# A change to a kernel

A Trainium2 kernel in Tile for eight cores. Each change is traced through the code before it is run; then its result is given, and at the end why.

## The inputs

From the reference program:

~~~python
D_MODEL = 1024
BATCH = 1
SEQ = 512
DEPTH = 2
CHUNK = 64
Q_BLOCK = 128
EPS = 1e-6
SSD_HEAD_DIM = 64
SSD_WIDTH = D_MODEL // 2
SSD_HEADS = SSD_WIDTH // SSD_HEAD_DIM
SSD_GROUPS = 2
SSD_STATE = 64
CONV_WIDTH = 4
XBC_WIDTH = SSD_WIDTH + 2 * SSD_GROUPS * SSD_STATE
POOL_WINDOWS = (2, 4, 8, 16)
POOL_GROUPS = len(POOL_WINDOWS)
POOL_WIDTH = D_MODEL // 4
POOL_GROUP_DIM = POOL_WIDTH // POOL_GROUPS
SB_HEAD_DIM = 64
SB_WIDTH = D_MODEL // 4
SB_HEADS = SB_WIDTH // SB_HEAD_DIM
MIX_WIDTH = SSD_WIDTH + POOL_WIDTH + SB_WIDTH
IN_WIDTH = SSD_WIDTH + XBC_WIDTH + SSD_HEADS + POOL_WIDTH + 3 * SB_WIDTH
PEER_HEADS = 8
PEER_TOPK = 16
N_KEYS = 128
N_EXPERTS = N_KEYS * N_KEYS
PEER_QDIM = 256
PEER_HALF = PEER_QDIM // 2
PEER_BLOCK = 128
kernel_name = "hybrid_ssd_pool_stickbreak_peer"
_drawn_inputs = setup_float32
def setup_float32(seed: int = 0):
    key = jax.random.key(0)
    ks = jax.random.split(key, 22)
    L, D = DEPTH, D_MODEL
    f32 = jnp.float32
    nrm = jax.random.normal
    dt0 = jnp.exp(jax.random.uniform(ks[9], (L, SSD_HEADS), f32,
                                     float(np.log(1e-3)), float(np.log(1e-1))))
    return {
        'x': nrm(ks[0], (BATCH, SEQ, D), f32),
        'c': nrm(ks[1], (BATCH, D), f32),
        'ada_w': nrm(ks[2], (L, D, 6 * D), f32) * (0.5 * D ** -0.5),
        'ada_b': nrm(ks[3], (L, 6 * D), f32) * 0.01,
        'mix_norm_g': 1.0 + 0.05 * nrm(ks[4], (L, D), f32),
        'ffn_norm_g': 1.0 + 0.05 * nrm(ks[5], (L, D), f32),
        'w_in': nrm(ks[6], (L, D, IN_WIDTH), f32) * D ** -0.5,
        'conv_w': nrm(ks[7], (L, CONV_WIDTH, XBC_WIDTH), f32) * CONV_WIDTH ** -0.5,
        'conv_b': nrm(ks[8], (L, XBC_WIDTH), f32) * 0.01,
        'dt_bias': dt0 + jnp.log(-jnp.expm1(-dt0)),
        'a_log': jnp.log(jax.random.uniform(ks[10], (L, SSD_HEADS), f32, 1.0, 16.0)),
        'd_skip': 1.0 + 0.05 * nrm(ks[11], (L, SSD_HEADS), f32),
        'ssd_norm_g': 1.0 + 0.05 * nrm(ks[12], (L, SSD_WIDTH), f32),
        'pool_w': nrm(ks[13], (L, POOL_GROUPS, POOL_GROUP_DIM, POOL_GROUP_DIM), f32) * POOL_GROUP_DIM ** -0.5,
        'pool_scale': 1.0 + 0.1 * nrm(ks[14], (L, POOL_WIDTH), f32),
        'w_out': nrm(ks[15], (L, MIX_WIDTH, D), f32) * MIX_WIDTH ** -0.5,
        'peer_wq': nrm(ks[16], (L, D, PEER_HEADS * PEER_QDIM), f32) * D ** -0.5,
        'peer_keys': nrm(ks[17], (L, PEER_HEADS, 2, N_KEYS, PEER_HALF), f32) * PEER_HALF ** -0.5,
        'peer_u': nrm(ks[18], (L, N_EXPERTS, D), f32) * D ** -0.5,
        'peer_v': nrm(ks[19], (L, N_EXPERTS, D), f32),
        'final_norm_g': 1.0 + 0.05 * nrm(ks[20], (D,), f32),
    }
def setup_float32(seed=0):
    import zlib
    import numpy as np
    out = dict(_drawn_inputs(seed))
    spreads = {}
    factors = {'conv_b': 3.489}
    for name, (base, spread) in spreads.items():
        noise = np.random.default_rng([zlib.crc32(name.encode()), seed]).standard_normal(out[name].shape)
        drawn = base * np.exp(spread * noise) if base else spread * noise
        out[name] = jnp.asarray(drawn.astype(out[name].dtype))
    for name, factor in factors.items():
        out[name] = (out[name] * factor).astype(out[name].dtype)
    return out
def setup_inputs():
    return {k: jnp.asarray(v).astype(jnp.bfloat16) for k, v in setup_float32(0).items()}
~~~

## The kernel

This version passes the check below. Parts that the changes do not touch are left out, as marked.

~~~python
import ml_dtypes
import numpy as np
from concourse import bass, mybir
BF = mybir.dt.bfloat16
F32 = mybir.dt.float32
F16 = mybir.dt.float16
I32 = mybir.dt.int32
AF = mybir.ActivationFunctionType
ALU = mybir.AluOpType
AX = mybir.AxisListType
RG = [list(range(8))]
ALL = ("core_a", "core_b", "hbm")
EPS = 1e-6
NL = 2
WC = 482
# ... lines 16 to 52 left out
def kernel(tc, ins, outs, dbg=None):
    nc = tc.nc
    V, A, P, T, S = nc.vector, nc.scalar, nc.gpsimd, nc.tensor, nc.sync
# ... lines 56 to 71 left out
    with ExitStack() as es:
        es.enter_context(tc.manual_schedule(engines={ET.PE, ET.Activation, ET.DVE, ET.Pool, ET.SP}))
        cp = es.enter_context(tc.sbuf_pool(name="cst", bufs=1))
        wp = es.enter_context(tc.sbuf_pool(name="wts", bufs=1))
        up = es.enter_context(tc.sbuf_pool(name="ust", bufs=6))
        sp = es.enter_context(tc.sbuf_pool(name="act", bufs=1))
        s2 = es.enter_context(tc.sbuf_pool(name="act2", bufs=2))
        pp = es.enter_context(tc.psum_pool(name="ps", bufs=8))
        def bank(shape, dt=F32, name="b"):
            return pp.tile(shape, dt, name=name, tag="b")
        c_col = cp.tile([128, 1], BF, name="c_col")
        S.dma_start(out=c_col[:], in_=ins["c"][:, :].rearrange("o p -> p o"))
        cb = cp.tile([128, 1280], F16, name="cb")
# ... lines 85 to 87 left out
        st2 = cp.tile([96, 128], BF, name="st2")
        A.dma_start(out=st2[:], in_=ins["ada_b"][:, :].rearrange("l (k p) -> (l k) p", p=128))
        st1 = cp.tile([40, 128], BF, name="st1")
        P.dma_start(out=st1[0:16, :], in_=ins["mix_norm_g"][:, :].rearrange("l (k p) -> (l k) p", p=128))
        P.dma_start(out=st1[16:32, :], in_=ins["ffn_norm_g"][:, :].rearrange("l (k p) -> (l k) p", p=128))
        P.dma_start(out=st1[32:40, :], in_=ins["final_norm_g"][:].rearrange("(k p) -> k p", p=128))
# ... lines 94 to 104 left out
        def u_load(l, n=1, g=False):
            for _ in range(n):
                j = nld[l]
                if j >= 16:
                    return
                nld[l] += 1
                un = up.tile([128, 1024], BF, name="un")
                if g:
                    gate(un[0:1, 0:1])
                S.dma_start(out=un[:], in_=ins["peer_u"][l, 128 * j : 128 * j + 128, :])
                ust[l, j] = un
        epst = cp.tile([128, 1], F32, name="epst")
        V.memset(epst[:], EPS)
        ones1 = cp.tile([128, 128], F16, name="ones1")
        V.memset(ones1[:], 1.0)
        cond = cp.tile([128, 1], BF, name="cond")
        A.activation(cond[:], c_col[:], AF.Silu)
        tw = cp.tile([128, 1], F32, name="tw")
        def sqrt_table():
            A.activation(tw[:], epst[:], AF.Sqrt)
        sqrt_table()
        hd = cp.tile([128, 3, NL], BF, name="hd")
        for n, nm in enumerate(("dt_bias", "a_log", "d_skip")):
            A.dma_start(out=hd[:, n, :], in_=ins[nm][:, :].rearrange("l o -> o l").partition_broadcast(128))
        mod = cp.tile([128, NL, 48], F32, name="mod")
        adab = cp.tile([128, 96], F32, name="adab")
        identb = cp.tile([128, 128], BF, name="identb")
        V.tensor_copy(identb[:], cb[:, 0:128])
        def mod_mm(t, cnt, o):
            pm = bank([128, cnt])
            for j in range(cnt):
                T.matmul(pm[:, j : j + 1], lhsT=t[:, o + 128 * j : o + 128 * j + 128], rhs=cond[:], start=True, stop=True)
            sb = cp.tile([128, 48], F32, name="modp")
            V.tensor_copy(sb[:, 0:cnt], pm[:])
            rc = cp.tile([128, 8 * 48], F32, name="modr")
# ... lines 140 to 142 left out
        def mod_fin(rv, dst, bsl, cnt):
            red = cp.tile([128, 48], F32, name="modd")
            V.tensor_reduce(red[:, 0:cnt], rv.rearrange("p r f -> p f r"), axis=AX.X, op=ALU.add)
            V.tensor_add(dst, red[:, 0:cnt], adab[:, bsl])
        rva = mod_mm(ada0, 16, 0)
        pb = bank([128, 96], BF)
        T.transpose(pb[:], st2[:], identb[0:96, 0:96])
        V.tensor_copy(adab[:], pb[:])
        pg = bank([128, 40], BF)
        T.transpose(pg[:], st1[:], identb[0:40, 0:40])
        gv = cp.tile([128, 40], F32, name="gv")
        V.tensor_copy(gv[:], pg[:])
        def gate(t):
            P.memset(t, 0.0)
        cs1 = cp.tile([10, 128], BF, name="cs1")
        cs2 = cp.tile([10, 128], BF, name="cs2")
        V.memset(cs2[:], 0.0)
        cw = ins["conv_w"][:, :, :].rearrange("l k c -> (l k) c")
        cbias = ins["conv_b"]
        S.dma_start(out=cs1[0:8, 0:64], in_=cw[:, bass.ds(pid * 64, 64)])
        S.dma_start(out=cs1[8:10, 0:64], in_=cbias[:, bass.ds(pid * 64, 64)])
        S.dma_start(out=cs1[0:8, 64:128], in_=cw[:, bass.ds((pid // 4) * 64 + 512, 64)])
        S.dma_start(out=cs1[8:10, 64:128], in_=cbias[:, bass.ds((pid // 4) * 64 + 512, 64)])
        S.dma_start(out=cs2[0:8, 64:128], in_=cw[:, bass.ds((pid // 4) * 64 + 640, 64)])
        S.dma_start(out=cs2[8:10, 64:128], in_=cbias[:, bass.ds((pid // 4) * 64 + 640, 64)])
        pband = cp.tile([128, 2, 144], BF, name="pband")
        S.dma_start(out=pband[:], in_=pool_d[bass.ds(pid // 2, 1), :, :].rearrange("o p (k t) -> (o p) k t", k=2))
        cf = cp.tile([128, 256], F32, name="cf")
        psc = cp.tile([128, NL], BF, name="psc")
        pw = cp.tile([64, NL, 32], BF, name="pw")
        st3 = cp.tile([16, 64], BF, name="st3")
        kn = [cp.tile([128, 2, 128], BF, name=f"kn{l}") for l in range(NL)]
# ... lines 175 to 183 left out
        def fill(l, engs):
            for e in engs:
                j = ntr[l]
                if j >= 16:
                    return
                ntr[l] += 1
                un = ust.pop((l, j))
                pu = bank([128, 8, 128], BF)
                for k in range(8):
                    T.transpose(pu[:, k, :], un[:, 128 * k : 128 * k + 128], identb[:])
                dst = UT[:, :, 128 * j : 128 * j + 128]
                if e == "V":
                    V.tensor_copy(dst, pu[:])
                else:
                    A.copy(dst, pu[:])
        vts = [None, None]
        nv = [0, 0]
        def v_alloc(l):
            vts[l] = wp.tile([128, 16, 1024], BF, name=f"vt{l}", tag="vt")
        def v_load(l, n=1):
            if vts[l] is None:
                return
            for _ in range(n):
                j = nv[l]
                if j >= 16:
                    return
                nv[l] += 1
                S.dma_start(out=vts[l][:, j, :], in_=ins["peer_v"][l, 128 * j : 128 * j + 128, :])
        wo = [None, None]
        wq = [None, None]
        def load_wo(l):
            t = wo[l] = wp.tile([128, 8, 1024], BF, name=f"wo{l}", tag="wo")
            gate(t[0:1, 0, 0:1])
# ... lines 217 to 227 left out
        px = bank([128, 8, 64], BF)
        for k in range(8):
            T.transpose(px[:, k, :], x_own[:, 128 * k : 128 * k + 128], identb[0:64, 0:64])
        xT = cp.tile([128, 8, 64], F32, name="xT")
        sq = sp.tile([128, 8, 64], F16, name="sq")
        A.activation(sq[:], px[:], AF.Square)
        V.tensor_copy(xT[:], px[:])
        psn0 = bank([128, 64])
        for k in range(8):
            T.matmul(psn0[:], lhsT=ones1[:], rhs=sq[:, k, :], start=(k == 0), stop=(k == 7))
        def bcn(a, n=8, t=64):
            return a.unsqueeze(2).to_broadcast([128, n, t])
        TS = [slice(0, 32), slice(32, 64), slice(0, 64)]
        def rstd(psn, t=64):
            sd = sp.tile([128, 64], F32, name="sd")
            A.activation(sd[:, 0:t], psn[:], AF.Sqrt, scale=1.0 / 1024, bias=epst[:])
            rs = sp.tile([128, 64], F32, name="rs")
            V.reciprocal(rs[:, 0:t], sd[:, 0:t])
            return rs
        xa = sp.tile([128, 8, 64], F32, name="xa")
        xh = sp.tile([128, 8, 64], F16, name="xh")
        def xa_part(a, m0, m1, h=2):
            t = 64 if h == 2 else 32
            P.tensor_mul(xa[:, m0:m1, TS[h]], xT[:, m0:m1, TS[h]], bcn(a[:, m0:m1], m1 - m0, t))
        sd0 = sp.tile([128, 64], F32, name="sd")
        A.activation(sd0[:], psn0[:], AF.Sqrt, scale=1.0 / 1024, bias=epst[:])
        wl = []
        SEGS = [(0, 64, 512, 1), (64, 64, 1024, 4), (128, 64, 0, 1), (192, 64, 1152, 4), (256, 64, 1544, 2), (320, 64, 1800, 2), (384, 64, 1288, 2), (448, 32, 2056, 1), (480, 1, 1280, 1), (481, 1, 1280, 1)]
        def win_exchange(l, tag, engs):
            r = win_raw[l]
            ws = (sp if tag == "act" else wp).tile([128, 8, WC], BF, name="ws", tag=tag)
            for (o, n, src, rep), e in zip(SEGS, engs):
                if rep == 1:
                    d, s_ = ws[:, :, o : o + n], r[:, src : src + 8 * n].rearrange("p (s n) -> p s n", n=n)
                else:
                    d = ws[:, :, o : o + n].rearrange("p (s b) n -> p s b n", b=rep)
                    s_ = r[:, src : src + (8 // rep) * n].rearrange("p (s n) -> p s n", n=n).unsqueeze(2).to_broadcast([128, 8 // rep, rep, n])
                if e == "V":
                    V.tensor_copy(d, s_)
                elif e == "A":
                    A.copy(d, s_)
                else:
                    P.tensor_copy(d, s_)
            wl.append(wp.tile([128, 8, WC], BF, name=f"wl{l}", tag="wl"))
            a2a(wl[l][:], ws[:], "w")
        win_exchange(0, "act", "VVAAVVPPPP")
        rs0 = sp.tile([128, 64], F32, name="rs")
        V.reciprocal(rs0[:], sd0[:])
        for h, E in enumerate((V, P)):
            E.tensor_mul(xa[:, :, TS[h]], xT[:, :, TS[h]], rs0[:, TS[h]].unsqueeze(1).to_broadcast([128, 8, 32]))
        AB = {}
        def ab(l, w, gcol, shs, scs):
            a = cp.tile([128, 8], F32, name=f"A{l}{w}")
            V.scalar_tensor_tensor(a[:], mod[:, l, scs : scs + 8], 1.0, gv[:, gcol : gcol + 8], op0=ALU.add, op1=ALU.mult)
# ... lines 282 to 284 left out
        hf_cur = [None]
        def hf_dst(h):
            if hf_cur[0] is None:
                hf_cur[0] = sp.tile([128, 2, 8, 256], F16, name="hf")
            return hf_cur[0][:, h].rearrange("p k (r t) -> p k r t", r=8)
        def hk_done():
            t = hf_cur[0]
            hf_cur[0] = None
            return [t[:, :, k, :] for k in range(8)]
        def scale_half(h, l, w, rs, mode=None):
            hb = sp.tile([128, 8, 32], F16, name=f"hb{h}")
            a, sh = AB[l, w]
            E = P if mode == "P" else V
            if mode is None:
                V.tensor_mul(xa[:, :, TS[h]], xa[:, :, TS[h]], rs.unsqueeze(1).to_broadcast([128, 8, 32]))
            else:
                E.tensor_mul(xa[:, :, TS[h]], xa[:, :, TS[h]], bcn(a[:], 8, 32))
            E.tensor_add(hb[:], xa[:, :, TS[h]], bcn(sh, 8, 32))
            return hb
        def norm_half(l, w, psn, h):
            rs = rstd(psn, 32)
            hb = scale_half(h, l, w, rs[:, 0:32])
            coll(hf_dst(h), hb[:], "repeat", "R p k t -> S p k R t")
        def norm_gather(l, w, psn, first=False):
            if first:
                hbs = [scale_half(h, l, w, None, "V") for h in range(2)]
            else:
                rs = rstd(psn)
                hbs = [scale_half(h, l, w, rs[:, TS[h]]) for h in range(2)]
            ds = [hf_dst(h) for h in range(2)]
            with tc.collective(replica_groups=RG, shared_outs=ds, sems=2) as cc:
                incs = [cc.remote_dma_broadcast_einops(ds[h], hbs[h][:], remote_sem=cc.sems[h], repeat="R p k t -> S p k R t") for h in range(2)]
                for h in range(2):
                    cc.wait_inc(cc.sems[h], incs[h], acquire=[ds[h]])
            return hk_done()
        hk = norm_gather(0, 0, None, True)
        gate(cb[0:1, 128:129])
        S.dma_start(out=cb[:, 128:1280], in_=bfc_d[:, 128:1280])
        S.dma_start(out=cf[:], in_=fc_d[:, :])
        S.dma_start(out=psc[64:96, :], in_=ins["pool_scale"][:, :].rearrange("l d -> d l"))
        S.dma_start(out=pw[:], in_=ins["pool_w"][:, 0, :, :].rearrange("l c d -> c l d"))
        S.dma_start(out=st3[:], in_=ins["ssd_norm_g"][:, :].rearrange("l (k p) -> (l k) p", p=64))
        for l in range(NL):
            S.dma_start(out=kn[l][:], in_=ins["peer_keys"][l, 0, :, :, :].rearrange("i k d -> k i d"))
        gate(ada0[0:1, 2048:2049])
        for o in range(2048, 6144, 1024):
            S.dma_start(out=ada0[:, o : o + 1024], in_=ins["ada_w"][0, :, o : o + 1024])
# ... lines 332 to 346 stand in the diff
                for j in range(4):
                    V.tensor_scalar(dg[:, h, j, :], ident, cv[:, h, 4 * l + j : 4 * l + j + 1], None, op0=ALU.mult)
            return dg
        dg0 = mk_dg(0)
        ssg = cp.tile([64, 16], F32, name="ssg")
        hdf = cp.tile([128, 3, NL], F32, name="hdf")
        V.tensor_copy(hdf[:], hd[:])
        aneg = cp.tile([128, NL], F32, name="aneg")
        A.activation(aneg[:], hdf[:, 1, :], AF.Exp)
        V.tensor_scalar_mul(aneg[:], aneg[:], -1.0)
        dsk = cp.tile([64, NL, 64], F16, name="dsk")
        for l in range(NL):
            V.tensor_scalar(dsk[:, l, :], ident[0:64, 0:64], hdf[0:64, 2, l : l + 1], None, op0=ALU.mult)
        pcol = cp.tile([128, NL], F32, name="pcol")
        V.tensor_copy(pcol[64:96, :], psc[64:96, :])
        kT = cp.tile([128, NL, 2, 128], F16, name="kT")
        iota8 = cp.tile([128, 128, 8], F16, name="iota8")
# ... lines 364 to 396 stand in the diff
            dAb, Ed = EA[:, 0].rearrange("p a b -> p (a b)").bitcast(F16).rearrange("p (z a b) -> p z a b", z=2, a=4), EA[:, 1]
# ... lines 398 to 406 stand in the diff
            zs = []
            for i in range(4):
                z = bank([128, wd[i]])
# ... lines 410 to 437 stand in the diff
                for d in range(1, 4):
                    T.matmul(pac[:, d:4], lhsT=triext[:, 128:256], rhs=hl[:, z, 0 : 4 - d], start=False, stop=(z == 1 and d == 3), skip_group_check=True)
            Ac = sp.tile([128, 2, 4], F32, name="Ac")
            V.tensor_copy(Ac[:, 0, :], pac[:])
            V.tensor_scalar_mul(Ac[:, 1, :], pac[:], -1.0)
            pab = bank([128, 512])
            for t in range(4):
                for z in range(2):
                    T.matmul(pab[:, 128 * t : 512], lhsT=dAb[:, z, t, :], rhs=triext[:, 0 : 512 - 128 * t], start=(t == 0 and z == 0), stop=(t == 3 and z == 1), skip_group_check=True)
            for i in range(4):
                V.scalar_tensor_tensor(Ed[:, i, :], pab[:, 128 * i : 128 * i + 128], Ac[:, 0, i : i + 1], ssdmask, op0=ALU.subtract, op1=ALU.min)
            ysend = sp.tile([128, 512], F16, name="ysend")
            for i in range(4):
                z = zs[i]
                T.matmul(z[:, 0:128], lhsT=ident, rhs=maskneg, start=False, stop=False, skip_group_check=True)
# ... lines 453 to 467 stand in the diff
            xdt = sp.tile([128, 4, 64], F16, name="xdt")
            V.tensor_mul(xdt[:], ptr[:], dt[:].unsqueeze(2).to_broadcast([128, 4, 64]))
            for i in range(4):
# ... lines 471 to 485 stand in the diff
                (r_,) = cc.sems
                n = 0
                for h in range(2):
                    n += cc.remote_dma_broadcast_einops(yr[:, :, TS[h]], ysend[:, 256 * h : 256 * h + 256].rearrange("p (s t) -> p s t", s=8), remote_sem=r_, rearrange="R p S t -> S p R t")
# ... lines 490 to 497 stand in the diff
            A.activation(sq[:, m0:m1, TS[h]], xT[:, m0:m1, TS[h]], AF.Square)
            if isinstance(a, tuple):
                xa_part(AB[a][0], m0, m1, h)
            else:
                P.tensor_mul(xh[:, m0:m1, TS[h]], xT[:, m0:m1, TS[h]], bcn(a[:, m0:m1], m1 - m0, 32))
        def ones_mm(psn, m0, m1, h=2):
            for k in range(m0, m1):
                T.matmul(psn[:], lhsT=onesb, rhs=sq[:, k, TS[h]], start=(k == 0), stop=(k == 7), skip_group_check=True)
        def fin_mm(psn, pf, m0, m1, h):
            for k in range(m0, m1):
# ... lines 508 to 515 stand in the diff
            for g in range(2):
                for j in range(4):
                    T.matmul(pn[:, g, :], lhsT=onesb[0:64, 0:64], rhs=ysq[:, 4 * g + j, :], start=(j == 0), stop=(j == 3))
# ... lines 519 to 526 stand in the diff
            for q in range(4):
                pw_ = bank([128, 2, 64])
                for m in range(2):
                    for c in range(8):
                        T.matmul(pw_[:, m, :], lhsT=wo[l][:, c, 256 * q + 128 * m : 256 * q + 128 * m + 128], rhs=yr[:, c, :], start=(c == 0), stop=(c == 7))
                resid(pw_[:], l, 16, 2 * q, 2 * q + 2, a)
                if q > 1:
                    ones_mm(psn, 2 * q - 4, 2 * q - 2)
            ones_mm(psn, 4, 6)
            ones_mm(psn, 6, 8)
            return psn
        RECT = [(0, 1, 16, 0), (1, 2, 8, 16), (2, 4, 5, 24), (4, 8, 3, 34), (8, 16, 1, 46)]
        NCAND = 54
        def ffn(l, hk, vt, a_next, early, vpre, vend):
            qT = sp.tile([128, 2, 512], F16, name="qT", tag="qy")
            pq = [bank([128, 512]), bank([128, 512])]
            for h in range(2):
                hs = slice(256 * h, 256 * h + 256)
                for i in range(2):
                    for k in range(8):
                        T.matmul(pq[i][:, hs], lhsT=wq[l][:, k, 128 * i : 128 * i + 128], rhs=hk[k][:, h, :], start=(k == 0), stop=(k == 7), skip_group_check=True)
            A.copy(qT[:, 0, :], pq[0][:])
            V.tensor_copy(qT[:, 1, :], pq[1][:])
            act = sp.tile([128, 16, 512], F16, name="act")
            up_ = {}
            def U(j, half=None):
                if half != 1:
                    up_[j] = bank([128, 512])
                for k in range(8) if half is None else range(4 * half, 4 * half + 4):
                    T.matmul(up_[j][:].rearrange("p (h c) -> p h c", h=2), lhsT=UT[:, k, 128 * j : 128 * j + 128], rhs=hk[k], start=(k == 0), stop=(k == 7), skip_group_check=True)
                if half != 0:
                    A.activation(act[:, j, :], up_.pop(j)[:], AF.Gelu)
# ... lines 559 to 561 left out
            for h in range(2):
                psc_ = bank([128, 2, 2, 128])
                for t in range(2):
                    for i in range(2):
                        T.matmul(psc_[:, t, i, :], lhsT=qT[:, i, 256 * h + 128 * t : 256 * h + 128 * t + 128], rhs=kT[:, l, i, :], start=True, stop=True)
                V.scalar_tensor_tensor(
# ... lines 568 to 570 left out
                    iota_i.unsqueeze(1).to_broadcast([128, 4, 128]),
# ... lines 572 to 576 left out
            xe = 4 if l == 0 else 5
            for j in range(1, xe):
                U(j)
                early(j)
            for t in range(4):
                scr = [s2.tile([128, 128], F32, name="scr") for _ in range(2)]
# ... lines 583 to 594 left out
            code = sp.tile([128, 4, NCAND], I32, name="code")
            for a0, a1_, nb, o in RECT:
                na = a1_ - a0
                def vw(x, f):
                    return x[:, :, a0:a1_].unsqueeze(3).to_broadcast([128, 4, na, nb]) if f else x[:, :, 0:nb].unsqueeze(2).to_broadcast([128, 4, na, nb])
# ... lines 600 to 604 left out
            V.tensor_sub(cand[:], cand[:], mx[:].unsqueeze(2).to_broadcast([128, 4, NCAND]))
            V.scalar_tensor_tensor(cand[:].bitcast(I32), cand[:].bitcast(I32), -16384, code[:], op0=ALU.bitwise_and, op1=ALU.bitwise_or)
            sel = sp.tile([128, 4, 16], F32, name="sel")
            for t0 in (0, 2):
                scr2 = [s2.tile([128, NCAND], F32, name="scr2") for _ in range(2)]
                for t in range(2):
                    V.max(sel[:, t0 + t, 0:8], cand[:, t0 + t, :])
                for t in range(2):
                    V.match_replace(scr2[t][:], sel[:, t0 + t, 0:8], cand[:, t0 + t, :], -3.0e38)
                for t in range(2):
                    V.max(sel[:, t0 + t, 8:16], scr2[t][:])
            vals = sp.tile([128, 4, 3, 16], F16, name="vals")
            si = sel[:].bitcast(I32)
            ii = sp.tile([128, 4, 2, 16], I32, name="ii")
            ge = sp.tile([128, 4, 16], F32, name="ge")
            A.activation(ge[:], sel[:], AF.Exp)
            V.tensor_scalar(ii[:, :, 0, :], si, 7, 127, op0=ALU.logical_shift_right, op1=ALU.bitwise_and)
            V.tensor_scalar(ii[:, :, 1, :], si, 127, None, op0=ALU.bitwise_and)
            V.tensor_copy(vals[:, :, 0:2, :], ii[:])
            gs = sp.tile([128, 4], F32, name="gs")
            V.tensor_reduce(gs[:], ge[:], axis=AX.X, op=ALU.add)
            V.reciprocal(gs[:], gs[:])
            V.tensor_mul(vals[:, :, 2, :], ge[:], gs[:].unsqueeze(2).to_broadcast([128, 4, 16]))
            U(xe)
            early(xe)
            U(xe + 1, 0)
            pv = bank([48, 4, 128], F16)
            for t in range(4):
                T.transpose(pv[:, t, :], vals[:, t].rearrange("p q e -> p (q e)"), ident)
            U(xe + 1, 1)
            vs = sp.tile([48, 512], F16, name="vs", tag="pooled")
            V.tensor_copy(vs[:], pv[:].rearrange("p t c -> p (t c)"))
            kv = s2.tile([128, 3, 64], F16, name="kv")
            with tc.collective(replica_groups=RG, shared_outs=[kv[:]], sems=1) as cc:
                (r,) = cc.sems
                n = 0
                for q in range(3):
# ... lines 642 to 662 stand in the diff
                    for tt in range(4):
                        t = 4 * h + tt
                        T.matmul(pg_[:, tt, :], lhsT=ob_[:, :, t], rhs=oa[:, :, t], start=True, stop=True)
                    t0 = 8 * (c % 2) + 4 * h
                    A.copy(Gs[:, c // 2, :, :, t0 : t0 + 4].rearrange("p s i t -> p t (s i)"), pg_[:])
                if c % 2:
                    q = c // 2
                    a2a(Gr[:, q].rearrange("p r i t -> p r (i t)"), Gs[:, q].rearrange("p s i t -> p s (i t)"))
                for j in UAFTER[c]:
                    U(j)
            for j in range(14):
                coef(0, j)
            for j in range(16):
                if j >= 14:
                    coef(0, j)
                coef(1, j)
            if dbg:
                dbg(f"kv{l}", kv[:].rearrange("p q t -> p (q t)"))
                dbg(f"coef{l}", act[:, 0, :])
            sqrt_table()
            vpre()
            last = not isinstance(a_next, tuple)
            tick = [0]
            pend = []
            def pump(all_=False):
                while pend and (all_ or pend[0][0] <= tick[0]):
                    pend.pop(0)[1]()
                    if not all_:
                        break
            hst = {}
            def piece(h, m0, m1):
                n = m1 - m0
                hs = slice(256 * h, 256 * h + 256)
                os_ = s2.tile([128, 1024], F16, name="os_")[:, 0 : 256 * n].rearrange("p (s m t) -> p s m t", s=8, m=n)
                orv = s2.tile([128, 1024], F16, name="orv")[:, 0 : 256 * n].rearrange("p (s m t) -> p s m t", s=8, m=n)
                for m in range(m0, m1, 2):
                    pm = bank([128, 2, 256])
                    for mm in range(2):
                        for j in range(16):
                            T.matmul(pm[:, mm, :], lhsT=vt[:, j, 128 * (m + mm) : 128 * (m + mm) + 128], rhs=act[:, j, hs], start=(j == 0), stop=(j == 15), skip_group_check=True)
                        tick[0] += 1
                        if mm == 0:
                            pump()
                    A.copy(os_[:, :, m - m0 : m - m0 + 2, :], pm[:].rearrange("p m (s t) -> p s m t", s=8))
                    if m + 2 < m1:
                        pump()
                a2a(orv.rearrange("p s m t -> p s (m t)"), os_.rearrange("p s m t -> p s (m t)"))
                def red():
                    pr = bank([128, n, 32])
                    for r in range(8):
                        T.matmul(pr[:], lhsT=ident, rhs=orv[:, r, 0:n, :], start=(r == 0), stop=(r == 7))
                    resid(pr[:], l, 40, m0, m1, a_next, h)
                def ones():
                    if m0 == 0:
                        hst[h] = (bank([32, 1]), [bank([32, 4, 128], F16) for _ in range(2)]) if last else (bank([128, 32]),)
                    if last:
                        fin_mm(*hst[h], m0, m1, h)
                    else:
                        ones_mm(hst[h][0], m0, m1, h)
                    if m1 == 8:
                        if last:
                            final_half(h, *hst[h])
                        else:
                            norm_half(*a_next, hst[h][0], h)
                dl = 1 if n == 4 else 0
                pend.append((tick[0] + 1 + dl, red))
                pend.append((tick[0] + 2 + dl, ones))
            for h, m0, m1 in ((0, 0, 4), (0, 4, 8), (1, 0, 4), (1, 4, 6), (1, 6, 8)):
                piece(h, m0, m1)
            while len(pend) > 2:
# ... lines 733 to 738 stand in the diff
            sd = sp.tile([32, 1], F32, name="sdf")
            A.activation(sd[:], psn[:], AF.Sqrt, scale=1.0 / 1024, bias=epst[0:32])
            rs = sp.tile([32, 1], F32, name="rsf")
            V.reciprocal(rs[:], sd[:])
            yo = s2.tile([32, 1024], BF, name="yo", tag="yo")
            V.tensor_scalar(yo[:, 0:512], pf[0][:].rearrange("p k d -> p (k d)"), rs[:], None, op0=ALU.mult)
            A.activation(yo[:, 512:1024], pf[1][:].rearrange("p k d -> p (k d)"), AF.Copy, scale=rs[:])
            fin = wp.tile([32, 2, 8, 512], BF, name=f"fin{h}", tag=("g16", "wo")[h])
            with tc.collective(replica_groups=RG, shared_outs=[fin[:, 0], fin[:, 1]], sems=2) as cc:
                incs = [cc.remote_dma_broadcast_einops(fin[:, q], yo[:, 512 * q : 512 * q + 512], remote_sem=cc.sems[q], repeat="R p f -> S p R f") for q in range(2)]
                for q in range(2):
                    cc.wait_inc(cc.sems[q], incs[q], acquire=[fin[:, q]])
            ov = out[0, 256 * h : 256 * h + 256, :].rearrange("(r p) d -> p r d", p=32)
            for q in range(2):
                (S if q == 0 or h == 0 else A).dma_start(out=ov[:, :, 512 * q : 512 * q + 512], in_=fin[:, q])
        def nop(j=0):
            pass
        rvb, rvc = [], []
        def mid0():
            pass
        def adl1_setup():
            adl1 = wp.tile([128, 8456], BF, name="adl1", tag="g16")
            gate(adl1[0:1, 0:1])
            u_load(0, 3)
            for o in range(0, 6144, 1024):
                S.dma_start(out=adl1[:, o : o + 1024], in_=ins["ada_w"][1, :, o : o + 1024])
            win_raw.append(adl1[:, 6144:8456])
            for o in range(0, 2312, 1156):
# ... lines 767 to 773 stand in the diff
            T.transpose(pg3[:], st3[:], identb[0:16, 0:16])
            V.tensor_copy(ssg[:], pg3[:])
            pk = bank([128, NL, 2, 128], BF)
            for l in range(NL):
                for i in range(2):
# ... lines 779 to 787 stand in the diff
        hk = norm_gather(0, 1, psn)
        v_alloc(0)
        gate(vts[0][0:1, 0, 0:1])
        v_load(0, 1)
        u_load(0, 16)
        v_load(0, 16)
        rvc[0] = mod_mm(rvc[0], 48, 0)
        fill(0, "AVAVA")
        dgl = []
        def early0(j):
            if j == 0:
                win_exchange(1, "wo", "P" * 10)
                load_wq(1)
            if j < 5:
                fill(0, "A")
        def vpre0():
            mod_fin(rvc[0], modf[:, 48:96], slice(48, 96), 48)
            ab(1, 0, 8, 0, 8)
            ab(1, 1, 24, 24, 32)
            dgl.append(mk_dg(1))
            u_load(1, 1, True)
# ... lines 809 to 839 stand in the diff
~~~

## The check

Each version is built for the chip and then run in the instruction-level simulator with its race detector on. The run must end, and the outputs must be finite and agree with the reference within bounds. A version can fail by a data race, a semaphore race, a deadlock, NaN or inf, wrong values, a read of memory that it has not written, or a refusal by the build. The simulator fills memory that was never written with NaN and refuses most reads of bytes that still belong to an earlier tile. Tile gives a tile its slot at its first write; tiles of one tag take their slots in the order in which the code first writes them, while other ready work may be reordered; a deadlock over slots is found when the kernel is built.

## Change 1, to the kernel above

~~~diff
--- before.py
+++ after.py
@@ -332,15 +332,15 @@
         u_load(0, 6)
         load_wo(0)
         load_wq(0)
+        V.tensor_scalar_mul(cs1[:], cs1[:], 0.5)
+        V.tensor_scalar_mul(cs2[:], cs2[:], 0.5)
         pc = bank([128, 2, 10], BF)
         T.transpose(pc[:, 0, :], cs1[:], identb[0:10, 0:10])
         T.transpose(pc[:, 1, :], cs2[:], identb[0:10, 0:10])
         cv = cp.tile([128, 2, 10], F32, name="cv")
         V.tensor_copy(cv[:], pc[:])
         V.memset(cv[0:64, 1, :], 0.0)
-        V.memset(cv[0:64, 1, 3:8:4], 1.0)
-        cvh = cp.tile([128, 2, NL], F32, name="cvh")
-        V.tensor_scalar_mul(cvh[:], cv[:, :, 8:10], 0.5)
+        V.memset(cv[0:64, 1, 3:8:4], 0.5)
         def mk_dg(l):
             dg = cp.tile([128, 2, 4, 128], F16, name="dg", tag="dg")
             for h in range(2):
@@ -364,33 +364,39 @@
         P.tensor_copy(iota8[:], iota_i.unsqueeze(2).to_broadcast([128, 128, 8]))
         rw = cp.tile([128, 2, 515], F16, name="rw")
         P.memset(rw[:, :, 0:3], 0.0)
-        def mixer(l, hk, dg, mid, post):
-            w = wl[l]
+        def pj(l, hk, ps, lo, hi, h):
+            for k in range(8):
+                T.matmul(ps[:, 256 * h : 256 * h + 256], lhsT=wl[l][:, k, lo:hi], rhs=hk[k][:, h, :], start=(k == 0), stop=(k == 7), skip_group_check=True)
+        def tok(l, hk, pt, t):
+            for k in range(8):
+                T.matmul(pt[:, t, :], lhsT=hk[k][:, t // 2, 128 * (t % 2) : 128 * (t % 2) + 128], rhs=wl[l][:, k, 384:481], start=(k == 0), stop=(k == 7), skip_group_check=True)
+        def mixer_a(l, hk, st, part):
+            if part == 0:
+                st += [bank([128, 512]), bank([128, 512])]
+                pj(l, hk, st[0], 256, 384, 0)
+                pj(l, hk, st[1], 0, 128, 0)
+            else:
+                st += [bank([128, 512]), bank([128, 4, 97])]
+                pj(l, hk, st[2], 128, 256, 0)
+                tok(l, hk, st[3], 0)
+                tok(l, hk, st[3], 1)
+            return st
+        def mixer(l, hk, dg, st, post):
             wd = [512 - 128 * i for i in range(4)]
-            def pj(ps, lo, hi, h):
-                for k in range(8):
-                    T.matmul(ps[:, 256 * h : 256 * h + 256], lhsT=w[:, k, lo:hi], rhs=hk[k][:, h, :], start=(k == 0), stop=(k == 7), skip_group_check=True)
-            def tok(pt, t):
-                for k in range(8):
-                    T.matmul(pt[:, t, :], lhsT=hk[k][:, t // 2, 128 * (t % 2) : 128 * (t % 2) + 128], rhs=w[:, k, 384:481], start=(k == 0), stop=(k == 7), skip_group_check=True)
-            psq, p1, p2 = bank([128, 512]), bank([128, 512]), bank([128, 512])
-            pt = bank([128, 4, 97])
-            pj(psq, 256, 384, 0)
-            pj(p1, 0, 128, 0)
-            pj(p2, 128, 256, 0)
-            tok(pt, 0)
-            tok(pt, 1)
-            pj(psq, 256, 384, 1)
+            psq, p1, p2, pt = st
+            pj(l, hk, psq, 256, 384, 1)
             qs = sp.tile([64, 512], F16, name="qs")
             ks = sp.tile([64, 512], F16, name="ks")
             V.tensor_scalar_mul(qs[:], psq[0:64, :], 0.125)
             A.copy(ks[:], psq[64:128, :])
-            tok(pt, 2)
-            tok(pt, 3)
+            pj(l, hk, p1, 0, 128, 1)
+            V.tensor_copy(rw[:, 0, 3:515], p1[:])
+            pj(l, hk, p2, 128, 256, 1)
+            V.tensor_copy(rw[:, 1, 3:515], p2[:])
+            tok(l, hk, pt, 2)
+            tok(l, hk, pt, 3)
             dt = sp.tile([128, 4], F32, name="dt")
             A.activation(dt[:], pt[:, :, 96], AF.Softplus, bias=hdf[:, 0, l : l + 1])
-            xpv = sp.tile([128, 4, 96], F16, name="xpv")
-            V.tensor_copy(xpv[:], pt[:, :, 0:96])
             dA = sp.tile([128, 4], F32, name="dA")
             V.tensor_scalar_mul(dA[:], dt[:], aneg[:, l : l + 1])
             EA = sp.tile([128, 2, 4, 128], F32, name="EA", tag="t4")
@@ -398,9 +404,8 @@
             hl = sp.tile([128, 2, 4], F16, name="hl")
             V.tensor_copy(hl[:, 0, :], dA[:])
             V.tensor_sub(hl[:, 1, :], dA[:], hl[:, 0, :])
-            P.tensor_copy(dAb, hl[:].unsqueeze(3).to_broadcast([128, 2, 4, 128]))
-            pj(p1, 0, 128, 1)
-            V.tensor_copy(rw[:, 0, 3:515], p1[:])
+            xpv = sp.tile([128, 4, 96], F16, name="xpv")
+            V.tensor_copy(xpv[:], pt[:, :, 0:96])
             SW = sp.tile([128, 4, 4, 512], F16, name="SW", tag="act")
             SPt, W = SW[:, 0], SW[:, 1]
             D, M = SW[:, 2], SW[:, 3]
@@ -410,28 +415,20 @@
                 T.matmul(z[:], lhsT=ks[:, 128 * i : 128 * i + 128], rhs=qs[:, 128 * i : 512], start=True, stop=False, skip_group_check=True)
                 A.activation(SPt[:, i, 0 : wd[i]], z[:], AF.Softplus)
                 zs.append(z)
-            pj(p2, 128, 256, 1)
-            V.tensor_copy(rw[:, 1, 3:515], p2[:])
+            P.tensor_copy(dAb, hl[:].unsqueeze(3).to_broadcast([128, 2, 4, 128]))
             P.tensor_mul(SPt[:, :, 0:128], SPt[:, :, 0:128], mask01.unsqueeze(1).to_broadcast([128, 4, 128]))
             acts = []
             for h in range(2):
                 pcv = bank([128, 512])
+                T.matmul(pcv[:], lhsT=(cs1, cs2)[h][:], rhs=identb[0:10, 8 + l : 9 + l].to_broadcast([10, 512]), start=True, stop=False, skip_group_check=True)
                 for kk in range(4):
-                    T.matmul(pcv[:], lhsT=dg[:, h, kk, :], rhs=rw[:, h, kk : kk + 512], start=(kk == 0), stop=(kk == 3))
+                    T.matmul(pcv[:], lhsT=dg[:, h, kk, :], rhs=rw[:, h, kk : kk + 512], start=False, stop=(kk == 3), skip_group_check=True)
                 a = sp.tile([128, 512], F16, name=f"a{h}")
                 th = s2.tile([128, 512], F32, name="th", tag="os_")
-                xb = s2.tile([128, 512], F32, name="xb", tag="orv")
-                A.activation(th[:], pcv[:], AF.Tanh, scale=0.5, bias=cvh[:, h, l : l + 1])
-                A.activation(xb[:], pcv[:], AF.Identity, scale=0.5, bias=cvh[:, h, l : l + 1])
-                V.scalar_tensor_tensor(a[:], th[:], 1.0, xb[:], op0=ALU.add, op1=ALU.mult)
+                A.activation(th[:], pcv[:], AF.Tanh)
+                V.scalar_tensor_tensor(a[:], th[:], 1.0, pcv[:], op0=ALU.add, op1=ALU.mult)
                 acts.append(a)
             a1, a2 = acts
-            pp1 = bank([64, 512])
-            for t in range(4):
-                wt = min(144, 512 - 128 * t)
-                T.matmul(pp1[:, 128 * t : 128 * t + wt], lhsT=xpv[:, t, 0:64], rhs=pband[:, min(t, 1), 0:wt], start=(t == 0), stop=(t == 3), skip_group_check=True)
-            pooled = sp.tile([64, 512], F16, name="pooled")
-            A.copy(pooled[:], pp1[:])
             pac = bank([128, 4])
             for z in range(2):
                 T.matmul(pac[:], lhsT=triext[:, 0:128], rhs=hl[:, z, :], start=(z == 0), stop=False, skip_group_check=True)
@@ -453,15 +450,13 @@
                 T.matmul(z[:], lhsT=negtri, rhs=SPt[:, i, 0 : wd[i]], start=False, stop=(i == 3), skip_group_check=True)
                 for j in range(i + 1, 4):
                     T.matmul(z[:, 128 * (j - i) :], lhsT=negones, rhs=SPt[:, j, 0 : wd[j]], start=False, stop=(j == 3), skip_group_check=True)
+                if i < 2:
+                    A.activation(W[:, i, 0 : wd[i]], z[:], AF.Exp)
             A.activation(D[:, :, 0:128], Ed, AF.Exp)
             for i in range(3):
-                if i < 3:
-                    A.activation(D[:, i, 128 : wd[i]], pab[:, 128 * (i + 1) : 512], AF.Exp, bias=Ac[:, 1, i : i + 1])
-            for i in range(4):
+                A.activation(D[:, i, 128 : wd[i]], pab[:, 128 * (i + 1) : 512], AF.Exp, bias=Ac[:, 1, i : i + 1])
+            for i in range(2, 4):
                 A.activation(W[:, i, 0 : wd[i]], zs[i][:], AF.Exp)
-            pmx = bank([128, 512])
-            T.matmul(pmx[64:96, :], lhsT=pw[:, l, :], rhs=pooled[:], start=True, stop=True, tile_position=(0, 64))
-            A.activation(ysend[64:96, :], pmx[64:96, :], AF.Copy, scale=pcol[64:96, l : l + 1])
             ptr = bank([128, 4, 64], F16)
             for i in range(4):
                 T.transpose(ptr[:, i, :], a1[0:64, 128 * i : 128 * i + 128], ident[0:64, 0:64])
@@ -471,15 +466,24 @@
                 pcb = bank([128, wd[i]])
                 T.matmul(pcb[:], lhsT=a1[64:128, 128 * i : 128 * i + 128], rhs=a2[64:128, 128 * i : 512], start=True, stop=True)
                 V.tensor_mul(M[:, i, 0 : wd[i]], pcb[:], D[:, i, 0 : wd[i]])
+            pp1 = bank([64, 512])
+            for t in range(4):
+                wt = min(144, 512 - 128 * t)
+                T.matmul(pp1[:, 128 * t : 128 * t + wt], lhsT=xpv[:, t, 0:64], rhs=pband[:, min(t, 1), 0:wt], start=(t == 0), stop=(t == 3), skip_group_check=True)
+            pooled = sp.tile([64, 512], F16, name="pooled")
+            A.copy(pooled[:], pp1[:])
+            po = bank([128, 512])
+            for i in range(4):
+                T.matmul(po[96:128, 128 * i : 512], lhsT=xpv[:, i, 64:96], rhs=W[:, i, 0 : wd[i]], start=(i == 0), stop=(i == 3), tile_position=(0, 96), skip_group_check=True)
+            A.copy(ysend[96:128, :], po[96:128, :])
+            pmx = bank([128, 512])
+            T.matmul(pmx[64:96, :], lhsT=pw[:, l, :], rhs=pooled[:], start=True, stop=True, tile_position=(0, 64))
+            A.activation(ysend[64:96, :], pmx[64:96, :], AF.Copy, scale=pcol[64:96, l : l + 1])
             py = bank([64, 512])
             T.matmul(py[:], lhsT=dsk[:, l, :], rhs=a1[0:64, :], start=True, stop=False, skip_group_check=True)
             for i in range(4):
                 T.matmul(py[:, 128 * i : 512], lhsT=xdt[:, i, :], rhs=M[:, i, 0 : wd[i]], start=False, stop=(i == 3), skip_group_check=True)
             V.tensor_mul(ysend[0:64, :], py[:], a2[0:64, :])
-            po = bank([128, 512])
-            for i in range(4):
-                T.matmul(po[96:128, 128 * i : 512], lhsT=xpv[:, i, 64:96], rhs=W[:, i, 0 : wd[i]], start=(i == 0), stop=(i == 3), tile_position=(0, 96), skip_group_check=True)
-            A.copy(ysend[96:128, :], po[96:128, :])
             sqrt_table()
             yr = s2.tile([128, 8, 64], F16, name="yr")
             with tc.collective(replica_groups=RG, shared_outs=[yr[:]], sems=1) as cc:
@@ -490,8 +494,9 @@
                 cc.wait_inc(r_, n, acquire=[yr[:]])
             if dbg:
                 dbg(f"ysend{l}", ysend[:])
-            post()
-            return yr
+            ysq = sp.tile([64, 8, 64], F16, name="ysq")
+            post(lambda: V.tensor_mul(ysq[:], yr[0:64], yr[0:64]))
+            return yr, ysq
         def resid(ps, l, gs, m0, m1, a, h=2):
             for m in range(m0, m1):
                 V.scalar_tensor_tensor(xT[:, m, TS[h]], ps[:, m - m0, :], mod[:, l, gs + m : gs + m + 1], xT[:, m, TS[h]], op0=ALU.mult, op1=ALU.add)
@@ -508,8 +513,7 @@
                 T.transpose(pf[k // 4][:, k % 4, :], xh[:, k, TS[h]], ident)
                 T.matmul(psn[:], lhsT=sq[:, k, TS[h]], rhs=onesb[:, 0:1], start=(k == 0), stop=(k == 7), skip_group_check=True)
         def mix_out(l, yr, mid, a):
-            ysq = sp.tile([64, 8, 64], F16, name="ysq")
-            V.tensor_mul(ysq[:], yr[0:64], yr[0:64])
+            yr, ysq = yr
             yg = sp.tile([64, 8, 64], F32, name="yg", tag="yg")
             P.tensor_mul(yg[:], yr[0:64], ssg[:, 8 * l : 8 * l + 8].unsqueeze(2).to_broadcast([64, 8, 64]))
             pn = bank([64, 2, 64])
@@ -519,8 +523,8 @@
             sg = sp.tile([64, 2, 64], F32, name="sg")
             A.activation(sg[:], pn[:], AF.Sqrt, scale=1.0 / 256, bias=epst[0:64])
             rg = sp.tile([64, 2, 64], F32, name="rg")
-            V.reciprocal(rg[:], sg[:])
             for g in range(2):
+                V.reciprocal(rg[:, g], sg[:, g])
                 V.tensor_mul(yr[0:64, 4 * g : 4 * g + 4], yg[:, 4 * g : 4 * g + 4], rg[:, g, :].unsqueeze(1).to_broadcast([64, 4, 64]))
             mid()
             psn = bank([128, 64])
@@ -642,21 +646,21 @@
                     for h in range(2):
                         n += cc.remote_dma_broadcast_einops(kv[:, q, TS[h]], vs[16 * q : 16 * q + 16, 256 * h : 256 * h + 256], remote_sem=r, rearrange="R e (S t) -> S (R e) t")
                 cc.wait_inc(r, n, acquire=[kv[:]])
-            for j in range(xe + 2, xe + 5):
+            for j in range(xe + 2, min(xe + 5, 9)):
                 U(j)
             Gs = wp.tile([128, 4, 8, 16, 16], F16, name="Gs", tag="wo")
             Gr = wp.tile([128, 4, 8, 16, 16], F16, name="Gr", tag="g16")
             def coef(q, j):
                 av = act[:, j, 256 * q : 256 * q + 256].rearrange("p (r c t) -> p c r t", r=8, c=2)
                 V.tensor_mul(av, av, Gr[:, 2 * q : 2 * q + 2, :, j, :])
-            UAFTER = {0: (9,), 1: (), 2: (10,), 3: (), 4: (11,), 5: (12,), 6: (13,), 7: (14, 15)} if l == 0 else {0: (10,), 1: (), 2: (11,), 3: (), 4: (12,), 5: (), 6: (13,), 7: (14, 15)}
+            UAFTER = {0: (9,), 1: (), 2: (10,), 3: (11,), 4: (), 5: (12,), 6: (13,), 7: (14, 15)} if l == 0 else {0: (9,), 1: (10,), 2: (), 3: (11,), 4: (12,), 5: (), 6: (13,), 7: (14, 15)}
             for c in range(8):
                 oa = s2.tile([128, 128, 8], F16, name="oa", tag="os_")
                 ob_ = s2.tile([128, 128, 8], F16, name="obh", tag="orv")
                 def kb(q):
                     return kv[:, q, 8 * c : 8 * c + 8].unsqueeze(1).to_broadcast([128, 128, 8])
                 V.tensor_tensor(oa[:], iota8[:], kb(0), op=ALU.is_equal)
-                (P if c in (3, 5) else V).tensor_mul(oa[:], oa[:], kb(2))
+                (P if c in () else V).tensor_mul(oa[:], oa[:], kb(2))
                 V.tensor_tensor(ob_[:], iota8[:], kb(1), op=ALU.is_equal)
                 for h in range(2):
                     pg_ = bank([128, 4, 128])
@@ -733,6 +737,7 @@
                 pump(False) if pend[0][0] <= tick[0] else pend.pop(0)[1]()
             vend()
             pend.pop(0)[1]()
+            vend()
             pend.pop(0)[1]()
             vend()
         def final_half(h, psn, pf):
@@ -767,7 +772,7 @@
                 S.dma_start(out=win_raw[1][:, o : o + 1156], in_=ins["w_in"][1, :, o : o + 1156])
             u_load(0, 3)
             rvc.append(adl1)
-        def post0():
+        def post0(ysq_):
             rvb.append(mod_mm(ada0, 32, 2048))
             adl1_setup()
             pg3 = bank([64, 16], BF)
@@ -779,9 +784,12 @@
                     T.transpose(pk[:, l, i, :], kn[l][:, i, :], identb[:])
             A.copy(kT[:], pk[:])
             fill(0, "AVA")
+            ysq_()
             mod_fin(rvb[0], modf[:, 16:48], slice(16, 48), 32)
             ab(0, 1, 16, 24, 32)
-        yr = mixer(0, hk, dg0, mid0, post0)
+        st = mixer_a(0, hk, [], 0)
+        mixer_a(0, hk, st, 1)
+        yr = mixer(0, hk, dg0, st, post0)
         psn = mix_out(0, yr, lambda: fill(0, "AAA"), (0, 1))
         if dbg:
             dbg("xm0", xT[:].rearrange("p k t -> p (k t)"))
@@ -809,31 +817,42 @@
             u_load(1, 5)
             load_wo(1)
         vn = [0]
+        st1m, hkA = [], []
         def vend0():
             if vn[0] == 0:
                 v_alloc(1)
-                fill(1, "AVA")
+                fill(1, "AV")
+                hf = hf_cur[0]
+                hkA.extend(hf[:, :, k, :] for k in range(8))
+                mixer_a(1, hkA, st1m, 0)
+            elif vn[0] == 1:
+                fill(1, "V")
             else:
-                fill(1, "A")
+                fill(1, "AAA")
+                mixer_a(1, hkA, st1m, 1)
             vn[0] += 1
         ffn(0, hk, vts[0], (1, 0), early0, vpre0, vend0)
         if dbg:
             dbg("xT1", xT[:].rearrange("p k t -> p (k t)"))
         hk = hk_done()
         gate(vts[1][0:1, 0, 0:1])
+        v_load(1, 1)
         u_load(1, 4)
-        v_load(1, 11)
-        def post1():
-            gate(vts[1][0:1, nv[1], 0:1])
-            v_load(1, 1)
-            u_load(1, 3)
-            v_load(1, 4)
-            fill(1, "AVAVA")
-        yr = mixer(1, hk, dgl[0], nop, post1)
+        v_load(1, 8)
+        def post1(ysq_):
+            u_load(1, 1, True)
+            u_load(1, 2)
+            v_load(1, 2)
+            fill(1, "VA")
+            ysq_()
+            fill(1, "A")
+        yr = mixer(1, hk, dgl[0], st1m, post1)
         psn = mix_out(1, yr, lambda: fill(1, "AAA"), (1, 1))
         if dbg:
             dbg("xm1", xT[:].rearrange("p k t -> p (k t)"))
         hk = norm_gather(1, 1, psn)
         u_load(1, 16)
+        gate(vts[1][0:1, nv[1], 0:1])
+        v_load(1, 16)
         fill(1, "AVAV")
         ffn(1, hk, vts[1], gv[:, 32:40], nop, nop, nop)
~~~

### Trace

1. The diff in order.
 - cs1 and cs2 are halved in place; the memset of `cv` becomes 0.5; `cvh` goes.
 - `pj`, `tok` and a new `mixer_a` move out of `mixer`; four banks arrive through `st`.
 - In `mixer`, the p1 and p2 second halves, xpv and dAb are reordered.
 - The conv gains a bias matmul; Tanh takes no scale; `xb` (tag "orv") goes and V reads pcv.
 - Two W exps move up; pp1, po and pmx move down.
 - `ysq` moves into `post`; the reciprocal is split by group.
 - U ranges and `UAFTER` change; the oa multiply is always on V.
 - `vend` is called three times; fills, u_load and v_load of layer 1 are recounted.

2. Conv arithmetic. cs1 rows 0 to 7 hold taps and rows 8 to 9 the bias, all 128 columns written by four DMAs. cs2 is memset, then columns 64:128 are loaded, so every byte exists before `V.tensor_scalar_mul(cs1[:], cs1[:], 0.5)` and its cs2 twin. Halving bf16 values of this size is exact. cv, and so dg for both layers, carries half taps. The bypass channels 0:64 of h=1 had 1.0 at indices 3 and 7 and now have 0.5, which matches. So pcv is half of conv plus bias, provided the bias is right.

3. Does the bias matmul pick the right row? `lhsT=(cs1, cs2)[h][:]` is [10,128]; rhs is column 8+l of identb over 10 partitions, repeated 512 times. The product at channel m is cs[8+l, m]: row 8 for l=0, row 9 for l=1. For h=1, columns 0:64 are the memset zeros, as the old cvh had. Both operands are bf16 at partition 0. It writes all 512 columns with start=True; the four tap matmuls have start=False, so under the has_written rule of the Trainium skill's PSUM page they add. Then x/2·(1+tanh(x/2)) is `(th + 1) * pcv`: the same SiLU. The vector instruction has one PSUM input, pcv, and th in SBUF, which the PSUM page permits. It follows the Tanh through th, so ScalarE and VectorE do not meet in that bank.

4. Does a second start=True in p1, p2, psq or pt destroy the first half? In p1 the h=0 group covers columns 0:256 and ends before h=1 starts on 256:512. The clear removes bits, not data, and nothing accumulates into 0:256 afterwards. pt is four completed groups of 97 columns, 1552 bytes, inside one bank. The data stay.

5. Does early `mixer_a` read bytes not yet delivered? pend holds red and ones for pieces (h0,0-4), (h0,4-8), (h1,0-4), (h1,4-6), (h1,6-8). When `while len(pend) > 2` ends, only the last pair is left, so `norm_half` for h=0 has been issued and hf_cur is set. Part 0 uses `hk[k][:, 0, :]`; part 1 uses h=0 and tokens 0 and 1, where t // 2 = 0. Half 1 is first read in `mixer`, after the last ones call issued its collective. wl[1] comes from `win_exchange(1, ...)` in early0(0). PE may stall on half 0's arrival, but on every core that collective is issued before the stall, and its senders need none of the later PE work. No cross-core cycle is visible.

6. Do eight banks suffice? At the first vend, hst[1] is open and fill uses one at a time; st[0] and st[1] make three held. The last red adds pr, closed by resid. After the last ones, hst[1] closes in rstd. Third vend: two st, one fill bank at a time, then st[2] and st[3], four held. In `mixer`, psq, p1, p2 and pt close before the loop over z in code order. Then four z, one pcv at a time, then pac and pab: six at most. ptr, four pcb, pp1, po, pmx and py follow, each with its readers placed close behind. No first write needs a release that only comes later on its own queue.

7. Fill counts for layer 1. Loads before vend: 1 + 5 = 6. Fills: 2, 1, 3 = 6, so ust has j=0..5. Then 4 loads (6..9), one gated (10), two more (11, 12); fills VA and A take 6..8, AAA 9..11. `u_load(1, 16)` brings 13..15; AVAV fills 12..15. Total 16, all before ffn(1).
 Is slot pressure a deadlock? At j=12 the un tiles 6..12 are seven against bufs=6. That load on the sync queue waits for the transposes of j=6, which lie in `fill(1, "VA")` after it in the code but on PE; tile 6 was loaded earlier on the sync queue, and PE needs nothing behind j=12. The gate for j=10 is only the fifth outstanding tile. It resolves.

8. V loads for layer 1: 1 + 8 + 2 = 11, then gate on `nv[1]` = 11 and the rest to 16. The gate byte is inside the tile and overwritten by load 11. vt is complete before ffn(1)'s pieces.

9. Is every U run once? l=0, xe=4: 1..3, 4, 5, then range(6, 9), then 9,10,11,12,13,14,15. l=1, xe=5: 1..4, 5, 6, then 7, 8, then 9 to 15 through UAFTER. U(0) lies among lines left out and is untouched. `c in ()` is false, so V multiplies oa.

10. Reordering inside `mixer`. The W exp for i<2 follows z's negtri and all negones matmuls (i=0: j=1..3, stop at 3), so z is final; i=2,3 are exponentiated later and po comes after all four. dAb is copied before pab reads it. xpv is written before pp1 and po. pooled is copied before pmx. ysend rows 0:64, 64:96 and 96:128 are all written before the sends.

11. `ysq`. The lambda captures yr, which `mixer` does not rebind, and runs in post0 and post1 after `cc.wait_inc(... acquire=[yr[:]])`. `yr, ysq = yr` unpacks the pair. The in-place yr update in mix_out comes after the ysq read on VectorE. rg[:, g] is written before its use in each trip. For tag "orv", removing xb leaves only ffn users, whose order is unchanged.

12. Weighing: each suspicion closed on printed lines. The riskiest new access is the early read of hf half 0 in vend0, closed by `norm_half` for h=0 standing before the loop's exit at two pending entries. Next is the seven-tile un pressure, closed by PE's independence from that load. The forecast is a clean run with agreeing values.

Verdict before the run: it passes the check (chance of passing: 84 in 100).

### Result

The version passed the check.

## Why change 1 passed

A near version read memory that it had not written, or went out of bounds:

~~~text
concourse.bass_interp.WorkerFailure: Worker process crashed during simulation: 1 (exit code 1), 2 (exit code 1), 3 (exit code 1), 4 (exit code 1), 5 (exit code 1), 6 (exit code 1), 7 (exit code 1), 8 (exit code 1)
Worker 1 raised RuntimeError: Attempt to read data for sbuf tensor vt1_1958 (id: 182) accessed memory that's potentially conflicting with
- vt0_834 (line 202, id: 101)
(The other workers' errors are in this exception's `raised`, and on stderr.)
~~~

From that version to this one:

~~~diff
--- before.py
+++ after.py
@@ -853,4 +853,6 @@
         hk = norm_gather(1, 1, psn)
         u_load(1, 16)
+        gate(vts[1][0:1, nv[1], 0:1])
+        v_load(1, 16)
         fill(1, "AVAV")
         ffn(1, hk, vts[1], gv[:, 32:40], nop, nop, nop)
~~~

The place where the near version broke is the layer 1 load count for `vts[1]`. The change cuts the earlier loads to `v_load(1, 1)`, `v_load(1, 8)` and, in `post1`, `v_load(1, 2)`: 11 chunks, indices 0 to 10. `piece` reads `vt[:, j, ...]` for `j in range(16)`, and `nop` is passed for all three hooks of the last `ffn`, so the five chunks 11 to 15 must be loaded before it. The added `v_load(1, 16)` does that, stopping at `j >= 16`; the `gate` before it writes one bf16 element of chunk 11, which load 11 then overwrites.

The near version lacks just those two lines. Its message says a read of `vt1` touched bytes conflicting with `vt0`. Both are tag "vt" in pool `wp`, `bufs=1`, so unwritten chunks of `vt1` still hold `vt0`. The message names no instruction; the matmul of `piece` is the likely reader. In the kernel before the change, `v_load(1, 11)` and then 1 + 4 in `post1` made 16.

The deciding rule comes from the check and the message: the simulator refuses most reads of bytes that still belong to an earlier tile, so the bytes that the matmul of `piece` reads must be written under the new tile first. The other risks (half bias, `hf` half 0, banks, `un` slots) close on printed lines, and the pass agrees.

On a chip. No chip run of this version is shown, and a pass in the simulator leaves that open.

The trace in hindsight. The forecast was right. Step 8 decided it: 1 + 8 + 2 = 11, gate on chunk 11, the rest to 16, all before `ffn(1)`; recounted, it holds, and the near run fails precisely without those lines. Step 1 is false on one point: `po` does not move down but up, from behind `py` to a place ahead of `pmx` and `py`; steps 6 and 10 use the order that the diff really gives, so the forecast does not suffer. Step 8's "gate byte" is one bf16 element, two bytes, which load 11 overwrites all the same. Step 12 ranked the early `hf` read as riskiest, while the run that failed was over `vt`. The pass settles for the simulator the doubts on the early half-0 read, the eight banks and the seven `un` tiles against six slots. Step 9 leaned on an unprinted `U(0)`.

To carry over. When a change moves or recounts chunked loads into a tile that reuses another tile's slot, add up the chunks loaded on every path before the reader and compare with the reader's full loop range.
